# A change to a kernel

A Trainium2 kernel in Tile for eight cores. Each change is traced through the code before it is run; then its result is given, and at the end why.

## The inputs

From the reference program:

~~~python
D_MODEL = 1024
BATCH = 1
SEQ = 256
DEPTH = 2
DEC_BATCH = 1
DEC_SEQ = 1024
PAST_LEN = 128
N_MIXERS = 2
N_ATTN_LAYERS = (DEPTH + 1) // 2
N_CONV_LAYERS = DEPTH // 2
HEAD_DIM = 64
N_HEADS = D_MODEL // HEAD_DIM
N_KV_HEADS = 4
GROUP = N_HEADS // N_KV_HEADS
Q_DIM = N_HEADS * HEAD_DIM
KV_DIM = N_KV_HEADS * HEAD_DIM
QKV_DIM = Q_DIM + 2 * KV_DIM
Q_BLOCK = 128
GRID_W = 64
ROPE_AXIS_DIM = HEAD_DIM // 2
ROPE_THETA = 10000.0
CONV_WIDTH = 31
CONV_PAD = CONV_WIDTH // 2
FFN_DIM = ((8 * D_MODEL + 3 * 256 - 1) // (3 * 256)) * 256
RMS_EPS = 1e-6
LN_EPS = 1e-5
kernel_name = "hybrid_axial_gqa_conformer_encoder"
_first_inputs = setup_float32
_narrow_inputs = setup_float32
~~~

The reference program's inputs, by name, type and shape, before any split over the cores:

~~~text
x_prompt: bfloat16 [1, 256, 1024]
x_sample: bfloat16 [1, 1024, 1024]
attn_norm_g: bfloat16 [1, 1024]
w_qkv: bfloat16 [1, 1024, 1536]
q_norm_g: bfloat16 [1, 64]
k_norm_g: bfloat16 [1, 64]
w_o: bfloat16 [1, 1024, 1024]
conv_norm_g: bfloat16 [1, 1024]
conv_w_in: bfloat16 [1, 1024, 2048]
conv_b_in: bfloat16 [1, 2048]
dw_w: bfloat16 [1, 31, 1024]
dw_b: bfloat16 [1, 1024]
conv_ln_g: bfloat16 [1, 1024]
conv_ln_b: bfloat16 [1, 1024]
conv_w_out: bfloat16 [1, 1024, 1024]
conv_b_out: bfloat16 [1, 1024]
ffn_norm_g: bfloat16 [2, 1024]
w_gate: bfloat16 [2, 1024, 2816]
w_up: bfloat16 [2, 1024, 2816]
w_down: bfloat16 [2, 2816, 1024]
final_norm_g: bfloat16 [1024]
~~~

## The kernel

This version passes the check below.

~~~python
from contextlib import ExitStack
import ml_dtypes
import numpy as np
import concourse.bass as bass
import concourse.tile as tile
from concourse import mybir
BF = mybir.dt.bfloat16
F32 = mybir.dt.float32
F16 = mybir.dt.float16
F32R = mybir.dt.float32r
A = mybir.AluOpType
AF = mybir.ActivationFunctionType
AX = mybir.AxisListType
ALL = ("core_a", "core_b", "hbm")
NS, NP, T = 128, 32, 160
FF = 2816
NF = FF // 128
WS = 160
NI, NE = 98, 62
WP = 64
W = WS + WP
RING = 26
def input_shard_spec():
    return {"x_prompt": (None, ALL, None), "x_sample": (None, ALL, None)}
def _rope_table():
    inv = (np.float32(10000.0) ** (-np.arange(0, 32, 2, dtype=np.float32) / np.float32(32))).astype(np.float32)
    out = np.zeros((8, 128, 2, T), np.float32)
    d = np.arange(128) % 64
    for r in range(8):
        loc = np.concatenate([np.arange(15, 113), np.arange(15), np.arange(113, 128)])
        tok = np.concatenate([128 * r + loc, 32 * r + np.arange(NP)])
        row = (tok // 64).astype(np.float32)
        col = (tok % 64).astype(np.float32)
        for p in range(128):
            a = (row if d[p] < 32 else col) * inv[d[p] % 16]
            out[r, p, 0] = np.cos(a)
            out[r, p, 1] = np.sin(a)
    return out
def _consts():
    c = np.zeros((128, 5, 128), np.float32)
    c[:, 0, :] = np.eye(128)
    c[:, 1, :] = 1.0
    for b in range(2):
        c[64 * b : 64 * b + 64, 2, 64 * b : 64 * b + 64] = 1.0
    for m in range(128):
        if m % 32 < 16:
            c[m + 16, 3, m] = -1.0
        else:
            c[m - 16, 3, m] = 1.0
    for s in range(4):
        for k in range(8):
            if 4 * k + s < 31:
                c[4 * k + s, 4, s * 8 + k] = 1.0
        c[32 * s : 32 * s + 32, 4, 64:96] = np.eye(32)
    return c
def bc(ap, n, axis=1):
    v = ap.unsqueeze(axis)
    shp = list(v.shape)
    shp[axis] = n
    return v.broadcast_to(shp)
def kernel(tc, ins, outs):
    nc = tc.nc
    PE, DVE, ACT, POOL = nc.tensor, nc.vector, nc.scalar, nc.gpsimd
    wq_d = ins["w_qkv"][0]
    grp = [list(range(8))]
    rope_d = nc.inline_tensor(_rope_table().reshape(8, 128, 2 * T), name="rope_tab")
    const_d = nc.inline_tensor(_consts().reshape(128, 640).astype(ml_dtypes.bfloat16), name="const_tab")
    with ExitStack() as es:
        P = es.enter_context(tc.sbuf_pool(name="persist", bufs=1))
        WT = es.enter_context(tc.sbuf_pool(name="wts", bufs=1))
        PS = es.enter_context(tc.psum_pool(name="psum", bufs=8))
        at = ExitStack()
        AP_ = at.enter_context(tc.sbuf_pool(name="attn", bufs=1))
        AW = at.enter_context(tc.sbuf_pool(name="attnw", bufs=2))
        def bank():
            return PS.tile([128, 512], F32, name="bk", tag="bk", bufs=8)
        def wblk(src, c0, k0=0, nk=8, gate=None):
            t = WT.tile([128, 8, 256], BF, name="wb", tag="wb", bufs=RING)
            if gate is not None:
                DVE.tensor_copy(t[0:1, 0, 0:1], gate)
            for a, b in ((0, nk // 2), (nk // 2, nk)):
                nc.sync.dma_start(
                    out=t[:, a:b, :],
                    in_=src[128 * (k0 + a) : 128 * (k0 + b), c0 : c0 + 256].rearrange("(k p) c -> p k c", p=128),
                )
            return t
        warm = AP_.tile([128, 512], BF, name="warm")
        DVE.memset(warm[:], 0.0)
        ACT.preload_act_table_set("natural_log_exp_and_others")
        wb_ = bank()
        for _ in range(10):
            PE.matmul(wb_[:], warm[:, 0:128], warm[:], start=True, stop=True)
        xs = AP_.tile([128, 1024], BF, name="xs")
        xp = AP_.tile([32, 1024], BF, name="xp")
        cst = P.tile([128, 640], BF, name="cst")
        vrA = AP_.tile([16, 128], BF, name="vrA")
        vrB = AP_.tile([96, 128], BF, name="vrB")
        DVE.memset(vrA[:], 0.0)
        DVE.memset(vrB[:], 0.0)
        nc.sync.dma_start(out=xs[0:98, :], in_=ins["x_sample"][0, 15:113, :])
        nc.scalar.dma_start(out=cst[:], in_=const_d[:, :])
        nc.sync.dma_start(out=xs[98:113, :], in_=ins["x_sample"][0, 0:15, :])
        nc.scalar.dma_start(out=xp[:], in_=ins["x_prompt"][0])
        nc.sync.dma_start(out=xs[113:128, :], in_=ins["x_sample"][0, 113:128, :])
        nc.sync.dma_start(out=vrA[0:8, :], in_=ins["attn_norm_g"][0].rearrange("(n c) -> n c", c=128))
        for i, nm in enumerate(("q_norm_g", "k_norm_g")):
            nc.scalar.dma_start(
                out=vrA[8 + i : 9 + i, :].rearrange("p (h c) -> p h c", h=2), in_=bc(ins[nm][0:1, :], 2)
            )
        wk_ = wblk(wq_d, 1024)
        wv_ = wblk(wq_d, 1280)
        wq = [wblk(wq_d, 256 * i) for i in range(4)]
        pid_p = nc.gpsimd.partition_id()
        rope = AP_.tile([128, 2, T], F32, name="rope")
        POOL.dma_start(out=rope[:], in_=rope_d[bass.ds(pid_p, 1), :, :].rearrange("r p (a t) -> (r p) a t", a=2))
        VR = {"ag": 0, "q_norm_g": 8, "k_norm_g": 9}
        dwr = AP_.tile([32, 1024], BF, name="dwr")
        def late_loads():
            r0 = 0
            for nm, ap in (
                ("fg0", ins["ffn_norm_g"][0]),
                ("fg1", ins["ffn_norm_g"][1]),
                ("cg", ins["conv_norm_g"][0]),
                ("bin", ins["conv_b_in"][0]),
                ("dwb", ins["dw_b"][0]),
                ("lng", ins["conv_ln_g"][0]),
                ("lnb", ins["conv_ln_b"][0]),
                ("bo", ins["conv_b_out"][0]),
                ("fin", ins["final_norm_g"]),
            ):
                n = ap.shape[0] // 128
                POOL.dma_start(out=vrB[r0 : r0 + n, :], in_=ap.rearrange("(n c) -> n c", c=128))
                VR[nm] = 16 + r0
                r0 += n
            POOL.dma_start(out=dwr[0:31, :], in_=ins["dw_w"][0])
        ident = cst[:, 0:128]
        ones = cst[:, 128:256]
        blk1 = cst[:, 256:384]
        rotT = cst[:, 384:512]
        sel = cst[:, 512:544]
        rep32 = cst[:, 576:608]
        def ffn_weights(li):
            g, u = [], []
            for i in range(11):
                g.append(wblk(ins["w_gate"][li], 256 * i))
                u.append(wblk(ins["w_up"][li], 256 * i))
            d = [[wblk(ins["w_down"][li], 256 * i, k0, min(8, NF - k0)) for k0 in (0, 8, 16)] for i in range(4)]
            return g, u, d
        eps6 = P.tile([128, 2], F32, name="eps6")
        DVE.memset(eps6[:, 0:1], 1e-6)
        DVE.memset(eps6[:, 1:2], 1e-5)
        rs = AP_.tile([128, 2], F32, name="rs")
        DVE.memset(rs[:], 1.0)
        VA = AP_.tile([128, 8, 4, 65], BF, name="VA")
        VAp = AP_.tile([128, 2, 4, 65], BF, name="VAp")
        vl = AP_.tile([128, 2, 4, 65], BF, name="vl")
        DVE.memset(vl[:, :, :, 64:65], 1.0)
        x = P.tile([128, 8, T], F32, name="x")
        xg = P.tile([128, 8, T], BF, name="xg")
        sq = P.tile([128, 8, T], BF, name="sq")
        xn = AP_.tile([128, 8, T], F16, name="xn")
        junk = AP_.tile([128, 1024], BF, name="junk")
        junk2 = AP_.tile([32, 1024], BF, name="junk2")
        vec = P.tile([128, 112], F32, name="vec")
        vt = bank()
        ACT.activation(junk[:], xs[:], AF.Square, accum_out=rs[:, 0:1])
        DVE.scalar_tensor_tensor(junk2[:], xp[:], 1.0, xp[:], A.mult, A.mult, accum_out=rs[0:32, 1:2])
        def V(nm, i=0, n=1):
            return vec[:, VR[nm] + i : VR[nm] + i + n]
        tvs = []
        for hf in range(2):
            tv = bank()[:].bitcast(BF)[:, 0 : 4 * T].rearrange("p (c t) -> p c t", t=T)
            for c in range(4):
                cc = 4 * hf + c
                PE.transpose(tv[:, c, 0:NS], xs[:, 128 * cc : 128 * cc + 128], ident)
                PE.transpose(tv[:, c, NS:T], xp[:, 128 * cc : 128 * cc + 128], cst[0:32, 0:32])
            tvs.append(tv)
        PE.transpose(vt[:].bitcast(BF)[:, 0:16], vrA[:], cst[0:16, 0:16])
        DVE.tensor_copy(vec[:, 0:16], vt[:].bitcast(BF)[:, 0:16])
        for c in range(8):
            tv = tvs[c // 4][:, c % 4, :]
            if c % 2:
                ACT.activation(xn[:, c, :], tv, AF.Copy, scale=V("ag", c))
            else:
                DVE.tensor_scalar(xn[:, c, :], tv, V("ag", c), None, A.mult)
        em = AP_.tile([128, 2], F32, name="em")
        E = AP_.tile([128, T], F32R, name="E")
        DVE.tensor_scalar(em[:], rs[:], 64e-6 / 1024, 64e-12, A.mult, A.add)
        DVE.tensor_scalar(E[:], cst[:, 544:576].unsqueeze(1).broadcast_to([128, 5, 32]), 0.0, None, A.mult)
        DVE.tensor_scalar(E[:, 0:NS], ident, em[:, 0:1], None, A.mult)
        DVE.tensor_scalar(E[0:32, NS:T], cst[0:32, 0:32], em[0:32, 1:2], None, A.mult)
        ACT.activation(rs[:], rs[:], AF.Ln, bias=eps6[:, 0:1], scale=1.0 / 1024)
        ACT.activation(rs[:], rs[:], AF.Exp, scale=-0.5)
        cosq = AP_.tile([128, T], F32, name="cosq")
        sinq = AP_.tile([128, T], F32, name="sinq")
        cosk = AP_.tile([128, T], F32, name="cosk")
        rq = AP_.tile([128, 128], F32R, name="rq")
        rk = AP_.tile([128, 128], F32R, name="rk")
        blkr = AP_.tile([128, 128], F32R, name="blkr")
        onesr = AP_.tile([128, 128], F32R, name="onesr")
        POOL.tensor_copy(blkr[:], blk1)
        POOL.tensor_copy(onesr[:], ones)
        POOL.tensor_scalar(rk[:], rotT, V("k_norm_g"), None, A.mult)
        POOL.tensor_scalar(cosk[:], rope[:, 0, :], V("k_norm_g"), None, A.mult)
        POOL.tensor_scalar(rq[:], rotT, V("q_norm_g"), None, A.mult)
        POOL.tensor_scalar(cosq[:], rope[:, 0, :], V("q_norm_g"), 0.125, A.mult, A.mult)
        POOL.tensor_scalar(sinq[:], rope[:, 1, :], 0.125, None, A.mult)
        def x_resid():
            for hf in range(2):
                ACT.copy(x[:, 4 * hf : 4 * hf + 4, :], tvs[hf])
        def rstd_from(ms, out, eps_ap, scale=1.0 / 1024):
            ACT.activation(out, ms, AF.Ln, bias=eps_ap, scale=scale)
            ACT.activation(out, out, AF.Exp, scale=-0.5)
        def qk_unit(wb, tabs, out3):
            cosg, sing, rot = tabs
            pv = bank()[:, 0 : 2 * T].rearrange("p (c t) -> p c t", t=T)
            for i in range(2):
                for k in range(8):
                    PE.matmul(pv[:, i, :], wb[:, k, 128 * i : 128 * i + 128], xn[:, k, :], start=(k == 0), stop=(k == 7))
            yield
            s2 = AW.tile([128, 2, T], F32R, name="s2", tag="s2")
            ACT.activation(s2[:], pv, AF.Square)
            mv = bank()[:, 0 : 2 * T].rearrange("p (c t) -> p c t", t=T)
            PE.matmul(mv, onesr[:], bc(E[:], 2), start=True, stop=False)
            PE.matmul(mv, blkr[:], s2[:], start=False, stop=True)
            tt = AW.tile([128, 2, T], F32, name="tt", tag="tt")
            ACT.activation(tt[:], mv, AF.Ln, scale=1.0 / 64)
            ACT.activation(tt[:], tt[:], AF.Exp, scale=-0.5)
            qf = AW.tile([128, 2, T], F32R, name="qf", tag="qf")
            DVE.tensor_tensor(qf[:], pv, tt[:], A.mult)
            yield
            rv = bank()[:, 0 : 2 * T].rearrange("p (c t) -> p c t", t=T)
            PE.matmul(rv, rot[:], qf[:], start=True, stop=True)
            t1 = AW.tile([128, 2, T], F32, name="t1", tag="t1")
            POOL.tensor_tensor(t1[:], qf[:], bc(cosg[:], 2), A.mult)
            t2 = AW.tile([128, 2, T], F32, name="t2", tag="t2")
            DVE.tensor_tensor(t2[:], rv, bc(sing, 2), A.mult)
            DVE.tensor_tensor(out3, t1[:], t2[:], A.add)
        w4 = P.tile([128, 32, 8], BF, name="w4")
        def prep_vecs():
            vtb = bank()
            PE.transpose(vtb[:].bitcast(BF)[:, 0:96], vrB[:], cst[0:96, 0:96])
            DVE.tensor_copy(vec[:, 16:112], vtb[:].bitcast(BF)[:, 0:96])
            w4p = bank()
            for g in range(32):
                for s in range(4):
                    PE.matmul(
                        w4p[32 * s : 32 * s + 32, 8 * g : 8 * g + 8],
                        dwr[0:31, 32 * g : 32 * g + 32],
                        sel[0:31, 8 * s : 8 * s + 8],
                        start=True,
                        stop=True,
                        tile_position=(0, 32 * s),
                    )
            DVE.tensor_copy(w4[:], w4p[:, 0:256].rearrange("p (g k) -> p g k", k=8))
        kloc = AP_.tile([128, 2, T], F16, name="kloc")
        KT = AP_.tile([128, 8, 2, T], F16, name="KT")
        KX = AP_.tile([128, 8, 2, T], F16, name="KX")
        VP = AP_.tile([32, 8, 4, 65], BF, name="VP")
        QT = AP_.tile([128, 8, T], F16, name="QT")
        with tc.collective(replica_groups=grp, shared_outs=[KT[:], VA[:], VP[:]], sems=3) as cc:
            k_sem, v_sem, p_sem = cc.sems
            ku = qk_unit(wk_, (cosk, rope[:, 1, :], rk), kloc[:])
            next(ku)
            x_resid()
            pv = bank()
            for k in range(8):
                PE.matmul(pv[:, 0:256], xn[:, k, 0:NS], wv_[:, k, :], start=(k == 0), stop=(k == 7))
            next(ku)
            pv2 = bank()
            for k in range(8):
                PE.matmul(pv2[0:32, 0:256], xn[:, k, NS:T], wv_[:, k, :], start=(k == 0), stop=(k == 7))
            for _ in ku:
                pass
            cc.remote_dma_broadcast_einops(KT[:], kloc[:], remote_sem=k_sem, repeat="R p c t -> S p R c t")
            ACT.activation(vl[:, 0, :, 0:64], pv[:, 0:256].rearrange("p (k d) -> p k d", d=64), AF.Copy, scale=rs[:, 0:1])
            ACT.activation(
                vl[0:32, 1, :, 0:64], pv2[0:32, 0:256].rearrange("p (k d) -> p k d", d=64), AF.Copy, scale=rs[0:32, 1:2]
            )
            cc.remote_dma_broadcast_einops(VA[:], vl[:, 0], remote_sem=v_sem, repeat="R p c t -> S p R c t")
            cc.remote_dma_broadcast_einops(VP[:], vl[0:32, 1], remote_sem=p_sem, repeat="R p c t -> S p R c t")
            wo = [wblk(ins["w_o"][0], 256 * i, gate=kloc[0:1, 0, 0:1] if i == 0 else None) for i in range(4)]
            late_loads()
            qu = [qk_unit(wq[u], (cosq, sinq[:], rq), QT[:, 2 * u : 2 * u + 2, :]) for u in range(4)]
            for st in range(3 + 2):
                for u in range(4):
                    if 0 <= st - u // 2 < 3:
                        next(qu[u], None)
            prep_vecs()
            cc.wait_inc(k_sem, 16, acquire=[KT[:]])
            cc.wait_inc(v_sem, 16, acquire=[VA[:]])
            cc.wait_inc(p_sem, 16, acquire=[VP[:]])
        def kx(eng, pr, j):
            eng(KX[64 * j : 64 * j + 64, :, pr, :], KT[64 - 64 * j : 128 - 64 * j, :, pr, :])
        KTp = AP_.tile([128, 2, 8, NP], F16, name="KTp")
        KXp = AP_.tile([128, 2, 8, NP], F16, name="KXp")
        QTp = AP_.tile([128, 8, NP], F16, name="QTp")
        def prompt_copies(c):
            if c == 0:
                POOL.tensor_copy(QTp[:], QT[:, :, NS:T])
            if c in (1, 2):
                dst, src = ((KTp, KT), (KXp, KX))[c - 1]
                POOL.tensor_copy(dst[:], src[:, :, :, NS:T].rearrange("p r c t -> p c r t"))
            if c < 4:
                for R in (2 * c, 2 * c + 1):
                    POOL.tensor_copy(VAp[32 * (R % 4) : 32 * (R % 4) + 32, R // 4, :, :], VP[:, R, :, :])
        def Ks(kv, j):
            return KT if kv % 2 == j else KX
        OT = P.tile([128, 8, T], BF, name="OT")
        Ds, PTs = {}, {}
        def pass1(c):
            kv = c // 2
            nmh = AW.tile([128, 2, 2], F32, name="nmh", tag="nmh", bufs=4)
            for half in range(2):
                S = [bank(), bank()]
                for j in range(2):
                    PE.matmul(
                        S[j][:],
                        QT[64 * j : 64 * j + 64, c, 0:NS],
                        Ks(kv, j)[64 * j : 64 * j + 64, 4 * half : 4 * half + 4, kv // 2, 0:NS],
                        start=True,
                        stop=True,
                    )
                for j in range(2):
                    DVE.tensor_reduce(nmh[:, half, j : j + 1], S[j][:], AX.X, A.max, negate=True)
                yield
            D = AW.tile([128, 128], BF, name="D", tag="D", bufs=4)
            nm = AW.tile([128, 2], F32, name="nm", tag="nm", bufs=4)
            DVE.tensor_tensor(nm[:], nmh[:, 0, :], nmh[:, 1, :], A.min)
            for j in range(2):
                for h in range(2):
                    hs = slice(64 * h, 64 * h + 64)
                    POOL.tensor_tensor(
                        D[64 * j : 64 * j + 64, hs], ident[hs, hs], nm[hs, j : j + 1].broadcast_to([64, 64]), A.mult
                    )
            Ds[c] = D
        def pass2(c):
            kv = c // 2
            D = Ds[c]
            PT = AW.tile([128, 2, 8, 128], BF, name="PT", tag="PT", bufs=3)
            PTs[c] = PT
            for half in range(2):
                S = [bank(), bank()]
                for j in range(2):
                    PE.matmul(
                        S[j][:],
                        ones[64 * j : 64 * j + 64, :],
                        bc(D[64 * j : 64 * j + 64, :], 4),
                        start=True,
                        stop=False,
                    )
                for b in range(4):
                    for j in range(2):
                        PE.matmul(
                            S[j][:, 128 * b : 128 * b + 128],
                            Ks(kv, j)[64 * j : 64 * j + 64, 4 * half + b, kv // 2, 0:NS],
                            QT[64 * j : 64 * j + 64, c, 0:NS],
                            start=False,
                            stop=(b == 3),
                        )
                for j in range(2):
                    ACT.activation(
                        PT[:, j, 4 * half : 4 * half + 4, :].rearrange("p b q -> p (b q)"), S[j][:], AF.Exp
                    )
                yield
        def av(c):
            kv = c // 2
            ob = bank()
            for j in range(2):
                for kb in range(8):
                    PE.matmul(
                        ob[:, 65 * j : 65 * j + 65],
                        PTs[c][:, j, kb, :],
                        VA[:, kb, kv, :],
                        start=(kb == 0),
                        stop=(kb == 7),
                    )
            obv = ob[:, 0:130].rearrange("p (h d) -> p h d", d=65)
            rc = AW.tile([128, 2, 1], F32, name="rc", tag="rc")
            DVE.reciprocal(rc[:], obv[:, :, 64:65])
            otok = AW.tile([128, 2, 64], BF, name="otok", tag="otok")
            for j in range(2):
                ACT.activation(otok[:, j, :], obv[:, j, 0:64], AF.Copy, scale=rc[:, j, :])
            yield
            tb = bank()[:].bitcast(BF)[:, 0:128]
            PE.transpose(tb, otok[:], ident)
            ACT.copy(OT[:, c, 0:NS], tb)
        NMp = AP_.tile([128, 4], F32, name="NMp")
        Dp = AP_.tile([128, 4, 128], BF, name="Dp")
        def prompt1():
            for hf in range(2):
                Sp = bank()
                for kk in range(2):
                    kv = 2 * hf + kk
                    for j in range(2):
                        PE.matmul(
                            Sp[64 * j : 64 * j + 64, 256 * kk : 256 * kk + 256],
                            QTp[64 * j : 64 * j + 64, 2 * kv : 2 * kv + 2, :],
                            (KTp if kv % 2 == j else KXp)[64 * j : 64 * j + 64, kv // 2, :, :],
                            start=True,
                            stop=True,
                        )
                DVE.tensor_reduce(
                    NMp[:, 2 * hf : 2 * hf + 2], Sp[:].rearrange("p (k t) -> p k t", t=256), AX.X, A.max, negate=True
                )
            POOL.tensor_tensor(Dp[:], bc(ident, 4), NMp[:].unsqueeze(2).broadcast_to([128, 4, 128]), A.mult)
        PTp = AP_.tile([128, 2, 4, 2, 64], BF, name="PTp")
        optok = AP_.tile([128, 4, 64], BF, name="optok")
        def prompt2():
            S = [bank(), bank()]
            for j in range(2):
                PE.matmul(
                    S[j][:],
                    ones[64 * j : 64 * j + 64, :],
                    bc(Dp[64 * j : 64 * j + 64, :, 64 * j : 64 * j + 64], 2),
                    start=True,
                    stop=False,
                )
            for kv in range(4):
                for b in range(2):
                    for j in range(2):
                        PE.matmul(
                            S[j][:, 256 * b + 64 * kv : 256 * b + 64 * kv + 64],
                            (KTp if kv % 2 == j else KXp)[64 * j : 64 * j + 64, kv // 2, 4 * b : 4 * b + 4, :],
                            QTp[64 * j : 64 * j + 64, 2 * kv : 2 * kv + 2, :],
                            start=False,
                            stop=(kv == 3 and b == 1),
                        )
            for j in range(2):
                ACT.activation(
                    PTp[:, :, :, j, :].rearrange("p b k q -> p (b k) q"),
                    S[j][:].rearrange("p (m q) -> p m q", q=64),
                    AF.Exp,
                )
        def prompt_av():
            ob = bank()
            for kv in range(4):
                for b in range(2):
                    PE.matmul(
                        ob[:, 65 * kv : 65 * kv + 65], PTp[:, b, kv, :, :], VAp[:, b, kv, :], start=(b == 0), stop=(b == 1)
                    )
            obv = ob[:, 0:260].rearrange("p (h d) -> p h d", d=65)
            rc = AP_.tile([128, 4, 1], F32, name="rcp")
            DVE.reciprocal(rc[:], obv[:, :, 64:65])
            DVE.tensor_tensor(optok[:], obv[:, :, 0:64], rc[:].broadcast_to([128, 4, 64]), A.mult)
            tb = bank()
            for kv in range(4):
                PE.transpose(tb[:].bitcast(BF)[0:64, 128 * kv : 128 * kv + 128], optok[:, kv, :], ident)
            tv = tb[:].bitcast(BF)[0:64, 0:512].rearrange("p (k j h q) -> p k j h q", k=4, j=2, h=2)
            OTv = OT[:].rearrange("p (k h) t -> p k h t", h=2)
            for j in range(2):
                (ACT.copy if j else DVE.tensor_copy)(OTv[64 * j : 64 * j + 64, :, :, NS:T], tv[:, :, j, :, :])
        ET = mybir.EngineType
        with tc.manual_schedule(engines={ET.PE, ET.Activation, ET.DVE, ET.Pool}):
            kx(DVE.tensor_copy, 0, 1)
            kx(ACT.copy, 0, 0)
            kx(POOL.tensor_copy, 1, 1)
            kx(ACT.copy, 1, 0)
            for c in range(2):
                for _ in pass1(c):
                    pass
            avs = {}
            for c in range(8):
                g1 = pass1(c + 2) if c < 6 else iter(())
                g2 = pass2(c)
                next(g1, None)
                next(g2, None)
                if c > 1:
                    next(avs[c - 2], None)
                next(g1, None)
                next(g2, None)
                next(g1, None)
                if c > 0:
                    avs[c - 1] = av(c - 1)
                    next(avs[c - 1])
                prompt_copies(c)
                if c == 4:
                    prompt1()
                if c == 5:
                    prompt2()
                if c == 6:
                    prompt_av()
            avs[7] = av(7)
            next(avs[7])
            next(avs[6], None)
            next(avs[7], None)
        at.close()
        CP = es.enter_context(tc.sbuf_pool(name="conv", bufs=1, reuse_waits="tile"))
        FW = es.enter_context(tc.sbuf_pool(name="ffnw", bufs=2, reuse_waits="tile"))
        hT = CP.tile([128, NF, T], BF, name="hT")
        Wd = CP.tile([128, 32, 8, 32], BF, name="Wd", tag="Wd")
        U4 = CP.tile([128, 4, 8, W], BF, name="U4", tag="U4")
        ub_ = CP.tile([128, 8, W], BF, name="ubuf")
        ue = CP.tile([128, 2, 4, NE], BF, name="ue")
        EV = CP.tile([128, 2, 10, 4, NE], BF, name="EV")
        def resid_evac(pv, o0, n, lo, nt, gname):
            xv = x[:, o0 : o0 + n, lo : lo + nt]
            DVE.tensor_tensor(xv, pv, xv, A.add)
            if gname is not None:
                DVE.tensor_tensor(xg[:, o0 : o0 + n, lo : lo + nt], xv, bc(V(gname, o0, n), nt, 2), A.mult)
            ACT.activation(sq[:, o0 : o0 + n, lo : lo + nt], xv, AF.Square)
        def proj_resid(nk, lhs, rhs, gname, lo=0, nt=T):
            per = 512 // nt
            for o0 in range(0, 8, per):
                n = min(per, 8 - o0)
                pb = bank()
                for o in range(n):
                    for k in range(nk):
                        PE.matmul(
                            pb[:, nt * o : nt * o + nt],
                            lhs(k, o0 + o),
                            rhs(k)[:, lo : lo + nt],
                            start=(k == 0),
                            stop=(k == nk - 1),
                        )
                resid_evac(pb[:, 0 : nt * n].rearrange("p (c t) -> p c t", t=nt), o0, n, lo, nt, gname)
        def norm_rstd(nm):
            ms = bank()
            for c in range(8):
                PE.matmul(ms[:, 0:T], ones, sq[:, c, :], start=(c == 0), stop=(c == 7))
            r = P.tile([128, T], F32, name=nm)
            rstd_from(ms[:, 0:T], r[:], eps6[:, 0:1])
            return r
        def ffn_up(gb, ub, r):
            def mm(out, blks, ff, ks):
                for k in ks:
                    PE.matmul(
                        out,
                        blks[ff // 2][:, k, 128 * (ff % 2) : 128 * (ff % 2) + 128],
                        xg[:, k, :],
                        start=(k == 0),
                        stop=(k == 7),
                    )
            def evac(gv, uv, f0, n):
                tg = FW.tile([128, 3, T], F32, name="tg", tag="tg")
                sg = FW.tile([128, 3, T], BF, name="sg", tag="sg")
                tu = FW.tile([128, 3, T], BF, name="tu", tag="tu")
                DVE.tensor_tensor(tg[:, 0:n, :], gv, bc(r[:], n), A.mult)
                ACT.activation(sg[:, 0:n, :], tg[:, 0:n, :], AF.Silu)
                DVE.tensor_tensor(tu[:, 0:n, :], uv, bc(r[:], n), A.mult)
                DVE.tensor_tensor(hT[:, f0 : f0 + n, :], sg[:, 0:n, :], tu[:, 0:n, :], A.mult)
            S = [[bank(), bank()] for _ in range(3)]
            for ks in (range(0, 5), range(5, 8)):
                for f in range(3):
                    for gi, blks in ((0, gb), (1, ub)):
                        mm(S[f][gi][:, 0:T], blks, f, ks)
            r = r()
            for f in range(3):
                evac(S[f][0][:, 0:T].unsqueeze(1), S[f][1][:, 0:T].unsqueeze(1), f, 1)
            for f0 in range(3, NF, 3):
                n = min(3, NF - f0)
                S = [bank(), bank()]
                for gi, blks in ((0, gb), (1, ub)):
                    for f in range(n):
                        mm(S[gi][:, T * f : T * f + T], blks, f0 + f, range(8))
                gv = S[0][:, 0 : T * n].rearrange("p (c t) -> p c t", t=T)
                uv = S[1][:, 0 : T * n].rearrange("p (c t) -> p c t", t=T)
                evac(gv, uv, f0, n)
        def down_lhs(db):
            return lambda k, o: db[o // 2][k // 8][:, k % 8, 128 * (o % 2) : 128 * (o % 2) + 128]
        def wo_mm(out, o, ks):
            for k in ks:
                PE.matmul(
                    out, wo[o // 2][:, k, 128 * (o % 2) : 128 * (o % 2) + 128], OT[:, k, :], start=(k == 0), stop=(k == 7)
                )
        So = [bank() for _ in range(5)]
        for ks in (range(0, 7), range(7, 8)):
            for o in range(5):
                wo_mm(So[o][:, 0:T], o, ks)
        for o in range(5):
            resid_evac(So[o][:, 0:T].unsqueeze(1), o, 1, 0, T, "fg0")
        pb = bank()
        for o in range(3):
            wo_mm(pb[:, T * o : T * o + T], 5 + o, range(8))
        resid_evac(pb[:, 0 : 3 * T].rearrange("p (c t) -> p c t", t=T), 5, 3, 0, T, "fg0")
        POOL.memset(ub_[:, :, 158:160], 0.0)
        POOL.memset(ub_[:, :, 222:224], 0.0)
        POOL.memset(EV[:, :, 0, :, :], 0.0)
        POOL.memset(EV[:, :, 9, :, :], 0.0)
        for g in range(0, 32, 4):
            POOL.tensor_tensor(
                Wd[:, g : g + 4, :, :].rearrange("p g k c -> p (g k) c"),
                bc(rep32, 32, 1),
                w4[:, g : g + 4, :].rearrange("p g k -> p (g k)").unsqueeze(2).broadcast_to([128, 32, 32]),
                A.mult,
            )
        gb, ub, db = ffn_weights(0)
        ffn_up(gb, ub, lambda: norm_rstd("rstdf0"))
        proj_resid(NF, down_lhs(db), lambda k: hT[:, k, :], "cg")
        ci = [wblk(ins["conv_w_in"][0], 256 * i) for i in (0, 4, 1, 5, 2, 6, 3, 7)]
        co = [wblk(ins["conv_w_out"][0], 256 * i) for i in range(4)]
        pid = DVE.partition_id()
        def conv_in(out, c, gi, lo, n):
            wt = ci[2 * (c // 2) + gi]
            for k in range(8):
                PE.matmul(
                    out, wt[:, k, 128 * (c % 2) : 128 * (c % 2) + 128], xg[:, k, lo : lo + n], start=(k == 0), stop=(k == 7)
                )
        def glu(pb, c0, nc_, lo, n, dst):
            tag = FW.tile([128, nc_, 2, n], F32, name="tag", tag="tag%d" % n)
            DVE.tensor_tensor(
                tag[:].rearrange("p c g t -> p (c g) t"),
                pb[:, 0 : 2 * nc_ * n].rearrange("p (c t) -> p c t", t=n),
                bc(rcv[:, lo : lo + n], 2 * nc_),
                A.mult,
            )
            for i in range(nc_):
                th = FW.tile([128, n], F32, name="th", tag="th%d" % n, bufs=3)
                ACT.activation(th[:], tag[:, i, 1, :], AF.Sigmoid, bias=V("bin", 8 + c0 + i))
                DVE.scalar_tensor_tensor(dst(c0 + i), tag[:, i, 0, :], V("bin", c0 + i), th[:], A.add, A.mult)
        def u4_copies(hs, lo, n, shrink):
            for j in range(4):
                for s in range(4):
                    m = n - s if shrink else n
                    a = lo if shrink else lo - s
                    o_ = U4[32 * s : 32 * s + 32, j, hs, a : a + m]
                    i_ = ub_[32 * j : 32 * j + 32, hs, a + s : a + s + m]
                    if (s + j) % 4 == 1:
                        ACT.copy(o_, i_)
                    elif (s + j) % 4 == 3:
                        POOL.tensor_copy(o_, i_)
                    else:
                        DVE.tensor_copy(o_, i_)
        rcv = None
        with tc.collective(replica_groups=grp, shared_outs=[EV[:]], sems=2) as cc:
            for hf in range(2):
                pb = bank()
                for c in range(4):
                    for gi in range(2):
                        a = NE * (2 * c + gi)
                        conv_in(pb[:, a : a + NE], 4 * hf + c, gi, NI, NE)
                if hf == 0:
                    rcv = norm_rstd("rstdc")
                glu(pb, 4 * hf, 4, NI, NE, lambda c: ue[:, c // 4, c % 4, :])
                cc.remote_dma_broadcast_einops(
                    EV[:, hf, 1:9, :, :], ue[:, hf], remote_sem=cc.sems[hf], repeat="R p c t -> S p R c t"
                )
            for hf in range(2):
                hs = slice(4 * hf, 4 * hf + 4)
                for w0, e0, n in ((15, 0, 15), (128, 15, 15), (WS + 15, 30, 32)):
                    POOL.tensor_copy(ub_[:, hs, w0 : w0 + n], ue[:, hf, :, e0 : e0 + n])
            for c in range(0, 8, 2):
                pb = bank()
                for i in range(2):
                    for gi in range(2):
                        a = NI * (2 * i + gi)
                        conv_in(pb[:, a : a + NI], c + i, gi, 0, NI)
                glu(pb, c, 2, 0, NI, lambda c: ub_[:, c, 30 : 30 + NI])
                if c % 4 == 2:
                    u4_copies(slice(c - 2, c + 2), 15, 128, False)
            for hf in range(2):
                cc.wait_inc(cc.sems[hf], 16, acquire=[EV[:, hf]])
        for c in range(8):
            POOL.tensor_scalar(x[:, c, :], x[:, c, :], V("bo", c), None, A.add)
        for hf in range(2):
            hs = slice(4 * hf, 4 * hf + 4)
            left = EV[:, hf, bass.ds(pid, 1), :, :].rearrange("p r c t -> p (r c) t")
            right = EV[:, hf, bass.ds(pid + 2, 1), :, :].rearrange("p r c t -> p (r c) t")
            DVE.tensor_copy(ub_[:, hs, 0:15], left[:, :, 15:30])
            DVE.tensor_copy(ub_[:, hs, 143:158], right[:, :, 0:15])
            DVE.tensor_copy(ub_[:, hs, WS : WS + 15], left[:, :, 47:62])
            DVE.tensor_copy(ub_[:, hs, WS + 47 : WS + 62], right[:, :, 30:45])
            u4_copies(hs, 0, 15, True)
            u4_copies(hs, 143, 80, False)
        v = CP.tile([128, 8, T], BF, name="v")
        v2 = CP.tile([128, 8, T], BF, name="v2")
        z = CP.tile([128, 8, T], BF, name="z")
        mu = P.tile([128, T], F32, name="mu")
        var = P.tile([128, T], F32, name="var")
        def depthwise(lo, nt, segs):
            for c0 in range(0, 8, 4):
                pb = bank()
                for c in range(4):
                    for o, n, off in segs:
                        b0 = nt * c + o
                        for k in range(8):
                            for j in range(4):
                                PE.matmul(
                                    pb[32 * j : 32 * j + 32, b0 : b0 + n],
                                    Wd[:, 4 * (c0 + c) + j, k, :],
                                    U4[:, j, c0 + c, off + 4 * k : off + 4 * k + n],
                                    start=(k == 0),
                                    stop=(k == 7),
                                    tile_position=(0, 32 * j),
                                )
                vv = v[:, c0 : c0 + 4, lo : lo + nt]
                DVE.tensor_tensor(
                    vv, pb[:, 0 : 4 * nt].rearrange("p (c t) -> p c t", t=nt), bc(V("dwb", c0, 4), nt, 2), A.add
                )
                ACT.activation(v2[:, c0 : c0 + 4, lo : lo + nt], vv, AF.Square)
            st = bank()
            for i, src in enumerate((v, v2)):
                for c in range(8):
                    PE.matmul(
                        st[:, nt * i : nt * i + nt], ones, src[:, c, lo : lo + nt], start=(c == 0), stop=(c == 7)
                    )
            m, r = mu[:, lo : lo + nt], var[:, lo : lo + nt]
            DVE.tensor_scalar(m, st[:, 0:nt], 1.0 / 1024, None, A.mult)
            DVE.tensor_tensor(r, m, m, A.mult)
            DVE.scalar_tensor_tensor(r, st[:, nt : 2 * nt], 1.0 / 1024, r, A.mult, A.subtract)
        def ln_apply(lo, nt):
            m, r = mu[:, lo : lo + nt], var[:, lo : lo + nt]
            for c in range(0, 8, 2):
                d = FW.tile([128, 2, nt], F32, name="d", tag="d%d" % nt)
                DVE.tensor_tensor(d[:], v[:, c : c + 2, lo : lo + nt], bc(m, 2), A.subtract)
                DVE.tensor_tensor(d[:], d[:], bc(r, 2), A.mult)
                for i in range(2):
                    ACT.activation(
                        z[:, c + i, lo : lo + nt], d[:, i, :], AF.Silu, bias=V("lnb", c + i), scale=V("lng", c + i)
                    )
        depthwise(0, NI, ((0, NI, 15),))
        depthwise(NI, NE, ((0, 15, 0), (15, 15, 113), (30, 32, WS)))
        rstd_from(var[:], var[:], eps6[:, 1:2], scale=1.0)
        for lo, nt in ((0, NI), (NI, NE)):
            ln_apply(lo, nt)
            proj_resid(
                8, lambda k, o: co[o // 2][:, k, 128 * (o % 2) : 128 * (o % 2) + 128], lambda k: z[:, k, :], "fg1", lo, nt
            )
        gb, ub, db = ffn_weights(1)
        ffn_up(gb, ub, lambda: norm_rstd("rstdf1"))
        EYs = (CP.tile([128, 8, 1024], BF, name="EYI", tag="Wd"), CP.tile([128, 8, 1024], BF, name="EYE", tag="U4"))
        rt = P.tile([128, 2], F32, name="rt")
        yo = CP.tile([128, 2, 1024], BF, name="yo")
        regs = ((0, NI), (NI, NE))
        with tc.collective(replica_groups=grp, shared_outs=[EYs[0][:], EYs[1][:]], sems=2) as cc:
            for ri, (lo, nt) in enumerate(regs):
                proj_resid(NF, down_lhs(db), lambda k: hT[:, k, :], "fin", lo, nt)
                tb = [bank()[:].bitcast(BF) for _ in range(1)]
                ms = bank()
                for c in range(8):
                    PE.matmul(ms[0:nt, 0:1], sq[:, c, lo : lo + nt], ones[:, 0:1], start=(c == 0), stop=(c == 7))
                rstd_from(ms[0:nt, 0:1], rt[0:nt, ri : ri + 1], eps6[0:nt, 0:1])
                for c in range(8):
                    PE.transpose(tb[0][0:nt, 128 * c : 128 * c + 128], xg[:, c, lo : lo + nt], ident)
                DVE.tensor_scalar(yo[0:nt, ri, 0:512], tb[0][0:nt, 0:512], rt[0:nt, ri : ri + 1], None, A.mult)
                ACT.activation(yo[0:nt, ri, 512:1024], tb[0][0:nt, 512:1024], AF.Copy, scale=rt[0:nt, ri : ri + 1])
                cc.remote_dma_broadcast_einops(
                    EYs[ri][0:nt], yo[0:nt, ri], remote_sem=cc.sems[ri], repeat="R p f -> S p R f"
                )
            for ri in range(2):
                cc.wait_inc(cc.sems[ri], 16, acquire=[EYs[ri][:]])
        so = outs[1][0].rearrange("(r p) f -> p r f", p=128)
        po = outs[0][0].rearrange("(r p) f -> p r f", p=32)
        nc.sync.dma_start(out=so[15:64], in_=EYs[0][0:49])
        nc.scalar.dma_start(out=so[64:113], in_=EYs[0][49:98])
        nc.sync.dma_start(out=so[0:15], in_=EYs[1][0:15])
        nc.scalar.dma_start(out=so[113:128], in_=EYs[1][15:30])
        nc.sync.dma_start(out=po, in_=EYs[1][30:62])
~~~

## The check

Each version is built for the chip and then run in the instruction-level simulator with its race detector on. The run must end, and the outputs must be finite and agree with the reference within bounds. A version can fail by a data race, a semaphore race, a deadlock, NaN or inf, wrong values, a read of memory that it has not written, or a refusal by the build. The simulator fills memory that was never written with NaN and refuses most reads of bytes that still belong to an earlier tile. Tile gives a tile its slot at its first write; tiles of one tag take their slots in the order in which the code first writes them, while other ready work may be reordered; a deadlock over slots is found when the kernel is built.

## Change 1, to the kernel above

~~~diff
--- before.py
+++ after.py
@@ -209,6 +209,7 @@
             for hf in range(2):
                 ACT.copy(x[:, 4 * hf : 4 * hf + 4, :], tvs[hf])
         def rstd_from(ms, out, eps_ap, scale=1.0 / 1024):
+            ACT.preload_act_table_set("natural_log_exp_and_others")
             ACT.activation(out, ms, AF.Ln, bias=eps_ap, scale=scale)
             ACT.activation(out, out, AF.Exp, scale=-0.5)
         def qk_unit(wb, tabs, out3):
@@ -237,22 +238,23 @@
             DVE.tensor_tensor(t2[:], rv, bc(sing, 2), A.mult)
             DVE.tensor_tensor(out3, t1[:], t2[:], A.add)
         w4 = P.tile([128, 32, 8], BF, name="w4")
+        dwT = AP_.tile([128, 8, 32], BF, name="dwT")
+        POOL.memset(dwT[:], 0.0)
         def prep_vecs():
             vtb = bank()
             PE.transpose(vtb[:].bitcast(BF)[:, 0:96], vrB[:], cst[0:96, 0:96])
             DVE.tensor_copy(vec[:, 16:112], vtb[:].bitcast(BF)[:, 0:96])
-            w4p = bank()
-            for g in range(32):
-                for s in range(4):
-                    PE.matmul(
-                        w4p[32 * s : 32 * s + 32, 8 * g : 8 * g + 8],
-                        dwr[0:31, 32 * g : 32 * g + 32],
-                        sel[0:31, 8 * s : 8 * s + 8],
-                        start=True,
-                        stop=True,
-                        tile_position=(0, 32 * s),
-                    )
-            DVE.tensor_copy(w4[:], w4p[:, 0:256].rearrange("p (g k) -> p g k", k=8))
+            dtb = bank()[:].bitcast(BF)[:, 0:256].rearrange("p (c t) -> p c t", t=32)
+            for c in range(8):
+                PE.transpose(dtb[:, c, 0:31], dwr[0:31, 128 * c : 128 * c + 128], cst[0:31, 0:31])
+            ACT.copy(dwT[:, :, 0:31], dtb[:, :, 0:31])
+            w4v = w4[:].rearrange("p (c j) k -> p j c k", j=4)
+            for j in range(4):
+                for sh in range(4):
+                    POOL.tensor_copy(
+                        w4v[32 * sh : 32 * sh + 32, j, :, :],
+                        dwT[32 * j : 32 * j + 32].rearrange("p c (k s) -> p s c k", s=4)[:, sh],
+                    )
         kloc = AP_.tile([128, 2, T], F16, name="kloc")
         KT = AP_.tile([128, 8, 2, T], F16, name="KT")
         KX = AP_.tile([128, 8, 2, T], F16, name="KX")
@@ -608,19 +610,19 @@
                 th = FW.tile([128, n], F32, name="th", tag="th%d" % n, bufs=3)
                 ACT.activation(th[:], tag[:, i, 1, :], AF.Sigmoid, bias=V("bin", 8 + c0 + i))
                 DVE.scalar_tensor_tensor(dst(c0 + i), tag[:, i, 0, :], V("bin", c0 + i), th[:], A.add, A.mult)
-        def u4_copies(hs, lo, n, shrink):
+        def u4_copies(hs):
+            i = 0
             for j in range(4):
-                for s in range(4):
-                    m = n - s if shrink else n
-                    a = lo if shrink else lo - s
-                    o_ = U4[32 * s : 32 * s + 32, j, hs, a : a + m]
-                    i_ = ub_[32 * j : 32 * j + 32, hs, a + s : a + s + m]
-                    if (s + j) % 4 == 1:
+                for sh in range(4):
+                    o_ = U4[32 * sh : 32 * sh + 32, j, hs, 0:220]
+                    i_ = ub_[32 * j : 32 * j + 32, hs, sh : sh + 220]
+                    if i in (2, 7, 12):
                         ACT.copy(o_, i_)
-                    elif (s + j) % 4 == 3:
+                    elif i in (4, 9, 14):
                         POOL.tensor_copy(o_, i_)
                     else:
                         DVE.tensor_copy(o_, i_)
+                    i += 1
         rcv = None
         with tc.collective(replica_groups=grp, shared_outs=[EV[:]], sems=2) as cc:
             for hf in range(2):
@@ -646,8 +648,6 @@
                         a = NI * (2 * i + gi)
                         conv_in(pb[:, a : a + NI], c + i, gi, 0, NI)
                 glu(pb, c, 2, 0, NI, lambda c: ub_[:, c, 30 : 30 + NI])
-                if c % 4 == 2:
-                    u4_copies(slice(c - 2, c + 2), 15, 128, False)
             for hf in range(2):
                 cc.wait_inc(cc.sems[hf], 16, acquire=[EV[:, hf]])
         for c in range(8):
@@ -660,62 +660,70 @@
             DVE.tensor_copy(ub_[:, hs, 143:158], right[:, :, 0:15])
             DVE.tensor_copy(ub_[:, hs, WS : WS + 15], left[:, :, 47:62])
             DVE.tensor_copy(ub_[:, hs, WS + 47 : WS + 62], right[:, :, 30:45])
-            u4_copies(hs, 0, 15, True)
-            u4_copies(hs, 143, 80, False)
-        v = CP.tile([128, 8, T], BF, name="v")
-        v2 = CP.tile([128, 8, T], BF, name="v2")
+            u4_copies(hs)
+        ND = WS + NP
+        v = CP.tile([128, 8, ND], BF, name="v")
+        v2 = CP.tile([128, 8, ND], BF, name="v2")
         z = CP.tile([128, 8, T], BF, name="z")
-        mu = P.tile([128, T], F32, name="mu")
-        var = P.tile([128, T], F32, name="var")
-        def depthwise(lo, nt, segs):
-            for c0 in range(0, 8, 4):
-                pb = bank()
-                for c in range(4):
-                    for o, n, off in segs:
-                        b0 = nt * c + o
-                        for k in range(8):
-                            for j in range(4):
-                                PE.matmul(
-                                    pb[32 * j : 32 * j + 32, b0 : b0 + n],
-                                    Wd[:, 4 * (c0 + c) + j, k, :],
-                                    U4[:, j, c0 + c, off + 4 * k : off + 4 * k + n],
-                                    start=(k == 0),
-                                    stop=(k == 7),
-                                    tile_position=(0, 32 * j),
-                                )
-                vv = v[:, c0 : c0 + 4, lo : lo + nt]
-                DVE.tensor_tensor(
-                    vv, pb[:, 0 : 4 * nt].rearrange("p (c t) -> p c t", t=nt), bc(V("dwb", c0, 4), nt, 2), A.add
-                )
-                ACT.activation(v2[:, c0 : c0 + 4, lo : lo + nt], vv, AF.Square)
-            st = bank()
-            for i, src in enumerate((v, v2)):
-                for c in range(8):
-                    PE.matmul(
-                        st[:, nt * i : nt * i + nt], ones, src[:, c, lo : lo + nt], start=(c == 0), stop=(c == 7)
-                    )
-            m, r = mu[:, lo : lo + nt], var[:, lo : lo + nt]
-            DVE.tensor_scalar(m, st[:, 0:nt], 1.0 / 1024, None, A.mult)
-            DVE.tensor_tensor(r, m, m, A.mult)
-            DVE.scalar_tensor_tensor(r, st[:, nt : 2 * nt], 1.0 / 1024, r, A.mult, A.subtract)
-        def ln_apply(lo, nt):
-            m, r = mu[:, lo : lo + nt], var[:, lo : lo + nt]
-            for c in range(0, 8, 2):
-                d = FW.tile([128, 2, nt], F32, name="d", tag="d%d" % nt)
-                DVE.tensor_tensor(d[:], v[:, c : c + 2, lo : lo + nt], bc(m, 2), A.subtract)
-                DVE.tensor_tensor(d[:], d[:], bc(r, 2), A.mult)
-                for i in range(2):
+        mu = P.tile([128, ND], F32, name="mu")
+        var = P.tile([128, ND], F32, name="var")
+        st = [bank(), bank()]
+        for c0 in range(0, 8, 2):
+            pb = bank()
+            for c in range(2):
+                for k in range(8):
+                    for j in range(4):
+                        PE.matmul(
+                            pb[32 * j : 32 * j + 32, ND * c : ND * c + ND],
+                            Wd[:, 4 * (c0 + c) + j, k, :],
+                            U4[:, j, c0 + c, 4 * k : 4 * k + ND],
+                            start=(k == 0),
+                            stop=(k == 7),
+                            tile_position=(0, 32 * j),
+                        )
+            vv = v[:, c0 : c0 + 2, :]
+            DVE.tensor_tensor(vv, pb[:, 0 : 2 * ND].rearrange("p (c t) -> p c t", t=ND), bc(V("dwb", c0, 2), ND, 2), A.add)
+            DVE.tensor_tensor(v2[:, c0 : c0 + 2, :], vv, vv, A.mult)
+            for c in range(2):
+                for i, src in enumerate((v, v2)):
+                    PE.matmul(st[i][:, 0:ND], ones, src[:, c0 + c, :], start=(c0 + c == 0), stop=(c0 + c == 7))
+        DVE.tensor_scalar(mu[:], st[0][:, 0:ND], 1.0 / 1024, None, A.mult)
+        DVE.tensor_tensor(var[:], mu[:], mu[:], A.mult)
+        DVE.scalar_tensor_tensor(var[:], st[1][:, 0:ND], 1.0 / 1024, var[:], A.mult, A.subtract)
+        rstd_from(var[:], var[:], eps6[:, 1:2], scale=1.0)
+        ACT.preload_act_table_set("silu_and_others")
+        for c in range(0, 8, 2):
+            d = FW.tile([128, 2, ND], F32, name="d", tag="d", bufs=2)
+            DVE.tensor_tensor(d[:], v[:, c : c + 2, :], bc(mu[:], 2), A.subtract)
+            DVE.tensor_tensor(d[:], d[:], bc(var[:], 2), A.mult)
+            for i in range(2):
+                for lo, n, w0 in ((0, NS, 0), (NS, NP, WS)):
                     ACT.activation(
-                        z[:, c + i, lo : lo + nt], d[:, i, :], AF.Silu, bias=V("lnb", c + i), scale=V("lng", c + i)
-                    )
-        depthwise(0, NI, ((0, NI, 15),))
-        depthwise(NI, NE, ((0, 15, 0), (15, 15, 113), (30, 32, WS)))
-        rstd_from(var[:], var[:], eps6[:, 1:2], scale=1.0)
-        for lo, nt in ((0, NI), (NI, NE)):
-            ln_apply(lo, nt)
-            proj_resid(
-                8, lambda k, o: co[o // 2][:, k, 128 * (o % 2) : 128 * (o % 2) + 128], lambda k: z[:, k, :], "fg1", lo, nt
+                        z[:, c + i, lo : lo + n], d[:, i, w0 : w0 + n], AF.Silu, bias=V("lnb", c + i), scale=V("lng", c + i)
+                    )
+        def co_mm(out, o, k):
+            PE.matmul(
+                out, co[o // 2][:, k, 128 * (o % 2) : 128 * (o % 2) + 128], z[:, k, :], start=(k == 0), stop=(k == 7)
             )
+        def co_evac(pv, o0, n):
+            for lo, m, t0 in ((0, 98, 15), (98, 15, 0), (113, 47, 113)):
+                xv = x[:, o0 : o0 + n, lo : lo + m]
+                DVE.tensor_tensor(xv, pv[:, :, t0 : t0 + m], xv, A.add)
+            xv = x[:, o0 : o0 + n, :]
+            DVE.tensor_tensor(xg[:, o0 : o0 + n, :], xv, bc(V("fg1", o0, n), T, 2), A.mult)
+            ACT.activation(sq[:, o0 : o0 + n, :], xv, AF.Square)
+        So = [bank() for _ in range(4)]
+        for k in range(8):
+            for o in range(4):
+                co_mm(So[o][:, 0:T], o, k)
+        for o in range(4):
+            co_evac(So[o][:, 0:T].unsqueeze(1), o, 1)
+        for o in range(4, 8, 2):
+            pb = bank()
+            for i in range(2):
+                for k in range(8):
+                    co_mm(pb[:, T * i : T * i + T], o + i, k)
+            co_evac(pb[:, 0 : 2 * T].rearrange("p (c t) -> p c t", t=T), o, 2)
         gb, ub, db = ffn_weights(1)
         ffn_up(gb, ub, lambda: norm_rstd("rstdf1"))
         EYs = (CP.tile([128, 8, 1024], BF, name="EYI", tag="Wd"), CP.tile([128, 8, 1024], BF, name="EYE", tag="U4"))
~~~

### Trace

Step 1. Hunks in diff order.
- `rstd_from`: gains `ACT.preload_act_table_set("natural_log_exp_and_others")`.
- `prep_vecs`: new tile `dwT` [128,8,32] BF in `AP_`, POOL memset; the `w4p` matmuls and their copy become eight transposes into `dtb`, one ACT copy and 16 POOL copies into `w4`.
- `u4_copies(hs)`: one width, 0:220, with engines chosen by `i`.
- The call inside the conv collective goes; the later two calls become one.
- Depthwise and LN: one pass over ND = 192 columns; `v`, `v2`, `mu`, `var`, `d` widen; `st` is two banks; a preload of `"silu_and_others"` appears.
- Output projection: `co_mm` and `co_evac` replace `proj_resid`; `z` changes to natural token order.

Step 2. Transposes: `PE.transpose(dtb[:, c, 0:31], dwr[0:31, 128 * c : 128 * c + 128], cst[0:31, 0:31])`. The input has 31 partitions by 128, the output 128 by 31 bf16. `dwr[0:31]` is filled by the POOL DMA in `late_loads()`, which is called before `prep_vecs()`; row 31 of `dwr` is unwritten and unread. Does the odd count harm? The Trainium skill's PSUM page says a 2-byte transpose writes words of two slots and zeroes the half-word after an odd last element. Block c starts at byte 64c, word-aligned; the zeroed slot is `dtb[:, c, 31]`, inside its own block and not read, since ACT copies `dtb[:, :, 0:31]`. The next block begins at element 32, so no neighbour is lost. The same page has such a transpose clear the bank's bits and overwrite; nothing accumulates in this bank. Whether a builder check refuses an odd count is not printed.

Step 3. Does `dwT` hold every byte read? `POOL.memset(dwT[:], 0.0)` writes all, then ACT overwrites 0:31, a write-after-write that Tile tracks. Column 31 stays zero, as tap 31 must.

Step 4. Mapping into `w4`. The old result was w4[32s+i, g, k] = dw[4k+s, 32g+i]. In the new one, `w4v[32sh+i, j, c, k]` is w4 at g = 4c+j, and the source is dwT[32j+i, c, 4k+sh] = dw[4k+sh, 128c+32j+i]. Since 32g+i = 128c+32j+i, they agree. First trip j=0, sh=0, c=0, k=0: dw[0, i]. Last trip j=3, sh=3, c=7, k=7: tap 31, zero. Shapes are [32,8,8] on both sides. POOL reads SBUF only, at starts that are multiples of 32. POOL reads of ACT data, and the later `Wd` reads of `w4` across Q7 cores, need waits; Tile's tracking supplies those from the accesses.

Step 5. U4 coverage. The matmul reads `U4[:, j, c0 + c, 4 * k : 4 * k + ND]`: k=0 gives 0:192, k=3 gives 12:204, k=7 gives 28:220. Writes are 0:220 on each of four quadrants for each j and hs. Exactly covered; 220:224 is unwritten and unread.

Sources are `ub_[..., sh : sh + 220]`, at most 3:223. Writers of `ub_`: 0:15 left, 15:30 `ue`, 30:128 glu, 128:143 `ue`, 143:158 right, 158:160 memset, 160:175 left, 175:207 `ue`, 207:222 right, 222:224 memset. No gap exists. Both `u4_copies` calls follow, in code, the halo copies of their own hf, and the glu writes precede them. The removed call carried no semaphore. Copies on ACT, POOL and DVE are in SBUF, bf16, legal.

Step 6. Convolution alignment. U4 row 32sh at column a holds ub_[a+sh], so output t sums dw[4k+sh]·ub_[t+4k+sh]. Sample token 0 at t=0 centres on tap 15, ub_ 15, which is token 0. Prompt token 0 at t=160 centres on ub_ 175, which is prompt token 0. Both match the old offsets (`off` 15 with lo token 15, and WS).

Step 7. Columns 128:160 of the 192 are mixtures. Do they turn to NaN? All taps read written finite data, so `v` is finite. `var` is E[v²]−mu² over 1024 channels plus 1e-5 before Ln; a negative argument needs a mean large against the spread, and these columns mix the same kind of data. z reads only w0 = 0:128 and 160:192, so they do not reach the output.

Step 8. PSUM groups. `pb[32j.., 192c : 192c+192]` uses 384 of 512 columns. Within c, the four j groups sit in four quadrants, and the skill's zero region is bank × written quadrants, so one start does not clear another. c=1 starts after c=0 has had its k=7. Clearing bits keeps c=0's data. `st[0]` and `st[1]` are different banks, each started once at channel 0 and stopped at 7. All matmuls there use full contraction, so no different row tiles meet.

Step 9. Bank slots, eight of tag `bk`. First writes run pb0, st0, st1, pb1, pb2, pb3, then So×4. st0 needs v of pb0, which depends on DVE alone; pb1 takes a free slot. Two slots, those of st0 and st1, are held throughout, and the pb tiles have the other six. No cycle.

Step 10. LN. `mu`, `var` are [128,192] with `bc(.,2)`, matching `d`. `scalar_tensor_tensor` has one PSUM input, `st[1]`. z order: 0:128 sample tokens, 128:160 prompt.

`co_evac` for x positions: lo=0, m=98, t0=15 gives tokens 15..112; lo=98, m=15, t0=0 gives tokens 0..14; lo=113, m=47, t0=113 gives tokens 113..127 and then prompt 0..31. This equals the `loc` order. `xg` and `sq` follow over all T. The first four o use own banks in k-interleaved order; the pairs o=4,5 and 6,7 run group after group in one bank. The `bo` add by POOL on `x` comes earlier and is tracked.

Step 11. Weight ring: `co` blocks are still all read before the `ffn_weights(1)` readers; first-write order is unchanged, 26 slots. No new cycle is seen.

Step 12. Space, in bytes per partition, padded to 32. P: 1280+32+5120+2560+2560+448+512+2560+1920+768+768+32 = 18560. WT: 26×4096 = 106496. CP: 7040+16384+16384+3584+992+9920+3072+3072+2560+4096 = 67104. FW: tg 3840, sg 1920, tu 1920, tag62 3968, tag98 3136, th62 768, th98 1248, d 3072, together 19872. Sum 212032 against about 212,800; about 800 remain. The margin is thin but positive; any further reserve is not printed. The attention phase adds only 512 for `dwT`, to about 77 KiB of the 87936 left, counting from about 208 KiB.

Step 13. Preloads. Does one change values? They load tables; the skill says the back end loads a set before each activation that needs one. `"silu_and_others"` as a name does not appear in the skill's table, which shows only some sets; no printed line refutes it.

Step 14. No fault was followed to failure. Remaining risks are the thin margin, the set name and the odd transpose. The riskiest new access is `U4[:, j, c0 + c, 28:220]` at k=7, closed by `o_ = U4[32 * sh : 32 * sh + 32, j, hs, 0:220]`. The forecast is a pass, with a build refusal as the next likeliest outcome.

Verdict before the run: it passes the check (chance of passing: 80 in 100).

### Result

The version passed the check.

## Why change 1 passed

A near version read memory that it had not written, or went out of bounds:

~~~text
concourse.bass_interp.WorkerFailure: Worker process crashed during simulation: 1 (exit code 1), 2 (exit code 1), 3 (exit code 1), 4 (exit code 1), 5 (exit code 1), 6 (exit code 1), 7 (exit code 1), 8 (exit code 1)
Worker 1 raised RuntimeError: Attempt to read data for sbuf tensor U4_1173 (id: 136) accessed memory that's potentially conflicting with
- sinq_217 (line 195, id: 35)
(The other workers' errors are in this exception's `raised`, and on stderr.)
~~~

From that version to this one:

~~~diff
--- before.py
+++ after.py
@@ -615,6 +615,6 @@
             for j in range(4):
                 for sh in range(4):
-                    o_ = U4[32 * sh : 32 * sh + 32, j, hs, 0 : W - 2 - sh]
-                    i_ = ub_[32 * j : 32 * j + 32, hs, sh : W - 2]
+                    o_ = U4[32 * sh : 32 * sh + 32, j, hs, 0:220]
+                    i_ = ub_[32 * j : 32 * j + 32, hs, sh : sh + 220]
                     if i in (2, 7, 12):
                         ACT.copy(o_, i_)
~~~

The place most easily broken is the far end of `U4`. With k = 7 the depthwise matmul reads `U4[:, j, c0 + c, 4 * k : 4 * k + ND]`, columns 28 to 219, on all 128 partitions, so each of the four shifted quadrants needs column 219.

`o_ = U4[32 * sh : 32 * sh + 32, j, hs, 0:220]` writes it for every `sh`. The source reaches column 222 of `ub_` at `sh` = 3, which `POOL.memset(ub_[:, :, 222:224], 0.0)` fills.

The near version wrote `0 : W - 2 - sh`. With W = 224 that is 222, 221, 220 and 219 columns, so only the quadrant of `sh` = 3 lacked column 219. That column meets tap 31, whose weight is zero, but it is still read. The message names a read of `U4_1173` over bytes potentially conflicting with `sinq_217`, a tile of the closed attention pool. It does not name the reading instruction, but in the code only the depthwise matmuls read `U4`, and of these only k = 7 reaches column 219.

The deciding rule is the checker's, stated with the check: most reads of bytes that still belong to an earlier tile are refused, and this matmul's read is one of them. The extents come from the code.

On a chip. No chip run of this version is shown, and a pass in the simulator leaves that open.

The trace in hindsight. The forecast was right. Step 5 decided it: reads end at 220, writes are 0:220 for every `sh`, and `ub_` is filled over 0:224; the counts hold on recount.

Step 12 says "to about 77 KiB of the 87936 left". The two attention pools sum to 77824 bytes, which is 76 KiB. Its 212032 recounts correctly.

The result settles, for the builder and simulator, the three doubts left open: the thin margin, the set name `"silu_and_others"` and the transpose with an odd count of 31. Steps 2, 12 and 13 each left one of these to unprinted builder behaviour.

To carry over. When shifted copies feed a sliding-window matmul over all partitions, compare the last column of the largest tap, a zero-weight padding tap included, with the last column written in the most shifted quadrant, and check that the source is written that far.
